# A change to a kernel

A Trainium2 kernel in Tile. Each change is traced through the code before it is run; then its result is given, and at the end why.

## The inputs

From the reference program:

~~~python
D_MODEL = 2048
BATCH = 1
SEQ = 256
DEPTH = 1
MIX_WIDTH = D_MODEL
ATTN_WIDTH = MIX_WIDTH // 2
CONV_WIDTH = MIX_WIDTH - ATTN_WIDTH
DIFF_HEAD_DIM = 64
DIFF_V_DIM = 2 * DIFF_HEAD_DIM
N_DIFF_HEADS = ATTN_WIDTH // DIFF_V_DIM
IN_COLS = 3 * ATTN_WIDTH + 2 * CONV_WIDTH
CONV_KERNEL = 31
D_FF = 5632
ROPE_THETA = 10000.0
Q_BLOCK = 128
RMS_EPS = 1e-6
LN_EPS = 1e-5
FFN_RESIDUAL_WEIGHT = 0.5
N_MOD = 9
POS_OFFSET_MAX = 1024
kernel_name = 'hybrid_diffattn_conformer_macaron_block'
_drawn_inputs = setup_inputs
def setup_inputs(seed: int = 0) -> dict:
    key = jax.random.key(seed)
    ks = jax.random.split(key, 32)
    f32 = jnp.float32
    D, F, L = D_MODEL, D_FF, DEPTH
    def nrm(k, shape, s):
        return jax.random.normal(k, shape, f32) * s
    gate_offset = jnp.repeat(jnp.tile(jnp.array([0.0, 0.0, 1.0], f32), 3), D)
    positions = (jnp.arange(SEQ, dtype=jnp.int32)[None, :]
                 + jax.random.randint(ks[2], (BATCH, 1), 0, POS_OFFSET_MAX, dtype=jnp.int32))
    return {
        'x': nrm(ks[0], (BATCH, SEQ, D), 1.0),
        'c': nrm(ks[1], (BATCH, D), 1.0),
        'positions': positions,
        'w_ada': nrm(ks[3], (L, D, N_MOD * D), 0.1 * D ** -0.5),
        'b_ada': nrm(ks[4], (L, N_MOD * D), 0.02) + gate_offset,
        'ffn1_norm': 1.0 + nrm(ks[5], (L, D), 0.02),
        'ffn1_w_gu': nrm(ks[6], (L, D, 2 * F), D ** -0.5),
        'ffn1_w_down': nrm(ks[7], (L, F, D), F ** -0.5),
        'mix_norm': 1.0 + nrm(ks[8], (L, D), 0.02),
        'w_in': nrm(ks[9], (L, D, IN_COLS), D ** -0.5),
        'q_norm': 1.0 + nrm(ks[10], (L, DIFF_HEAD_DIM), 0.02),
        'k_norm': 1.0 + nrm(ks[11], (L, DIFF_HEAD_DIM), 0.02),
        'lambda_q1': nrm(ks[12], (L, DIFF_HEAD_DIM), 0.1),
        'lambda_k1': nrm(ks[13], (L, DIFF_HEAD_DIM), 0.1),
        'lambda_q2': nrm(ks[14], (L, DIFF_HEAD_DIM), 0.1),
        'lambda_k2': nrm(ks[15], (L, DIFF_HEAD_DIM), 0.1),
        'subln': 1.0 + nrm(ks[16], (L, DIFF_V_DIM), 0.02),
        'conv_w': nrm(ks[17], (L, CONV_KERNEL, CONV_WIDTH), CONV_KERNEL ** -0.5),
        'conv_b': nrm(ks[18], (L, CONV_WIDTH), 0.02),
        'conv_ln_g': 1.0 + nrm(ks[19], (L, CONV_WIDTH), 0.02),
        'conv_ln_b': nrm(ks[20], (L, CONV_WIDTH), 0.02),
        'w_out': nrm(ks[21], (L, MIX_WIDTH, D), MIX_WIDTH ** -0.5),
        'ffn2_norm': 1.0 + nrm(ks[22], (L, D), 0.02),
        'ffn2_w_gu': nrm(ks[23], (L, D, 2 * F), D ** -0.5),
        'ffn2_w_down': nrm(ks[24], (L, F, D), F ** -0.5),
    }
def setup_inputs(seed=0):
    import zlib
    import numpy as np
    out = dict(_drawn_inputs(seed))
    spreads = {}
    factors = {'ffn1_norm': 5.569,
     'mix_norm': 3.45,
     'q_norm': 6.116,
     'k_norm': 6.576,
     'lambda_q2': 200.0,
     'subln': 155.055,
     'conv_b': 14.206,
     'conv_ln_g': 179.092,
     'conv_ln_b': 186.564,
     'ffn2_norm': 29.802,
     'lambda_q1': 3.284}
    for name, (base, spread) in spreads.items():
        noise = np.random.default_rng([zlib.crc32(name.encode()), seed]).standard_normal(out[name].shape)
        drawn = base * np.exp(spread * noise) if base else spread * noise
        out[name] = __import__('jax').numpy.asarray(drawn.astype(out[name].dtype))
    for name, factor in factors.items():
        out[name] = (out[name] * factor).astype(out[name].dtype)
    return out
~~~

## The kernel

This version passes the check below. Parts that the changes do not touch are left out, as marked.

~~~python
from collections import deque
from contextlib import ExitStack, nullcontext
import numpy as np
import concourse.bass as bass
import concourse.tile as tile
from concourse import mybir
from concourse._compat import with_exitstack
F32 = mybir.dt.float32
F32R = mybir.dt.float32r
BF16 = mybir.dt.bfloat16
I32 = mybir.dt.int32
U16 = mybir.dt.uint16
AF = mybir.ActivationFunctionType
ALU = mybir.AluOpType
AX = mybir.AxisListType
P = 128
D = 2048
S = 256
NT = 2
KT = 16
F = 5632
NCH = 22
NFT = 44
H = 8
DH = 64
CK = 31
UNITS = 3
PRE = 3
DVE_COLS = 2
SOONER = 150
AHEAD = 3
EXT = (1,) * 8 + (2,) * 4 + (3,) * 3
LOADS = [(0,), (1,), (2, 3), (4, 5), (6, 7)] + [(c,) for c in range(8, NCH)]
BY_TILE = 5
X_BEHIND = 2
AGAIN = [4, 5, 6]
EARLY = [[3, 8, 9], [4, 5, 6], [7, 10, 11], [12, 13, 14]]
EARLY_3 = [13, 14]
DUE = ((8, 4), (16, 6), (22, 8), (57, 16), (108, 24), (151, 32))
TAPS = (6, 5, 6, 6, 6, 6, 8, 6, 6, 6)
TAPS_OUT = 12
WIDE = tuple(range(CK - 9, CK - 1))
SEVEN = (3, 5, 8, 10, 13, 15, 17)
KEPT = 7
CROSSBAR = {0: False, 96: True}
AHEAD_2 = (1,) * 6 + (2,) * 4 + (3,) * 4
REST_2 = (0, 1, 14, 2, 6, 16, 3, 7, 10, 18, 4, 8, 11, 20, 5, 9, 12, 13)
PAIRS_2 = (14, 16, 18, 20)
RMS_EPS = 1e-6
LN_EPS = 1e-5
LAM_INIT = 0.8 - 0.6 * float(np.exp(-0.3 * 0))
NEG = -1e30
_COLS = {}
def _cols():
    pos = 0
    for name, n in (("c", KT), ("bada", 144), ("ident", P), ("n1", 16), ("nm", 16), ("n2", 16), ("convw", 8 * CK),
                    ("convb", 8), ("lng", 8), ("lnb", 8), ("subln", 1), ("qn", DH), ("kn", DH), ("lam", 4 * DH),
                    ("inv", 32), ("mask", P)):
        _COLS[name] = (pos, n)
        pos += n
    return pos
NCOLS = _cols()
@with_exitstack
def block_kernel(ctx: ExitStack, tc: tile.TileContext, x_in, pos_in, w_ada, small, w_gu1, w_dn1,
                 w_in, w_out, w_gu2, w_dn2, out):
    nc = tc.nc
    const = ctx.enter_context(tc.tile_pool(name="const", bufs=1))
    cbp = ctx.enter_context(tc.tile_pool(name="cbp", bufs=1))
    blkp = ctx.enter_context(tc.tile_pool(name="blkp", bufs=32))
    rawp = ctx.enter_context(tc.tile_pool(name="rawp", bufs=4))
    whp = ctx.enter_context(tc.tile_pool(name="whp", bufs=4))
    wlp = ctx.enter_context(tc.tile_pool(name="wlp", bufs=4))
    tmpp = ctx.enter_context(tc.tile_pool(name="tmpp", bufs=6))
    smp = ctx.enter_context(tc.tile_pool(name="smp", bufs=8))
    dramp = ctx.enter_context(tc.tile_pool(name="dramp", bufs=1, space=bass.MemoryType.DRAM))
    accp = ctx.enter_context(tc.tile_pool(name="accp", bufs=6, space=bass.MemoryType.PSUM))
    tpp = ctx.enter_context(tc.tile_pool(name="tpp", bufs=2, space=bass.MemoryType.PSUM))
    uid = [0]
    def nm(s):
        uid[0] += 1
        return f"{s}_{uid[0]}"
    def blk(shape, dtype=F32):
        return blkp.tile(shape, dtype, tag="blk", name=nm("blk"))
    def tmp(shape, dtype=F32):
        return tmpp.tile(shape, dtype, tag="tmp", name=nm("tmp"))
    def sm(shape, tag="sm"):
        return smp.tile(shape, F32, tag=tag, name=nm(tag))
    def acc_tile(shape=(P, 512)):
        return accp.tile(list(shape), F32, tag="acc", name=nm("acc"))
    def tp_tile(shape=(P, 512)):
        return tpp.tile(list(shape), F32, tag="tp", name=nm("tp"))
    cst = const.tile([P, NCOLS], F32, name="cst")
    pos_i = const.tile([P, NT], I32, name="pos_i")
    xb = [[blk([P, 1024]) for _ in range(2)] for _ in range(NT)]
    def xs(n, t):
        return xb[t][n // 2][:, n % 2 * 512:n % 2 * 512 + 512]
    first_cols = _COLS["nm"][0]
    nc.sync.dma_start(out=cst[:, :first_cols], in_=small[:, :first_cols])
    def load_x(t):
        for h in range(2):
            ld = nc.sync.dma_start(out=xb[t][h], in_=x_in[t * P:(t + 1) * P, h * 1024:(h + 1) * 1024])
        return ld
    load_x(0)
    def col(name):
        p0, n = _COLS[name]
        return cst[:, p0:p0 + n]
    ident = col("ident")
    c_col = const.tile([P, KT], F32, name="c_col")
    identb = const.tile([P, P], BF16, name="identb")
    maskb = const.tile([P, P], BF16, name="maskb")
    half = const.tile([P, 8], F32, name="half")
    nc.gpsimd.memset(half, -0.5)
    nc.scalar.activation(out=c_col, in_=col("c"), func=AF.Silu)
    c_bc = cbp.tile([P, D], F32, tag="c_bc", name="c_bc")
# ... lines 115 to 120 left out
    def rstd_of(ss, n, count, eps):
        nc.vector.tensor_scalar(out=ss, in0=ss, scalar1=1.0 / count, scalar2=eps, op0=ALU.mult, op1=ALU.add)
        nc.gpsimd.tensor_tensor(out=ss, in0=ss, in1=half[:, :n], op=ALU.pow)
    bg = deque()
    def fill(n):
        while n > 0 and bg:
            units, fn = bg.popleft()
            fn()
            n -= units
    def drain():
        fill(1000)
    later = []
    def after_tiles(n, fn):
        later.append([n, fn])
    def tick():
        for e in later:
            e[0] -= 1
        while later and later[0][0] <= 0:
            later.pop(0)[1]()
    def flush():
        while later:
            later.pop(0)[1]()
    ada_cols = {}
    def ada(j):
        g = j // 8
        if g not in ada_cols:
            ada_cols[g] = const.tile([P, 8], F32, name=f"ada{g}")
        raw = rawp.tile([P, D], F32, tag="raw", name=nm("raw"))
        nc.sync.dma_start(out=raw, in_=w_ada[j])
        nc.vector.tensor_tensor_reduce(out=raw, in0=raw, in1=c_bc, scale=1.0, scalar=0.0, op0=ALU.mult,
                                       op1=ALU.add, accum_out=ada_cols[g][:, j % 8:j % 8 + 1])
        n = 2 if j < 32 else 8
        if j % n == n - 1:
            p0, o = _COLS["bada"][0] + j + 1 - n, (j + 1 - n) % 8
            nc.vector.tensor_add(out=ada_cols[g][:, o:o + n], in0=ada_cols[g][:, o:o + n], in1=cst[:, p0:p0 + n])
    ada_next = [2]
    credit = [0.0]
    def ada_until(j):
        while ada_next[0] < j:
            ada(ada_next[0])
            ada_next[0] += 1
    def ada_due(rows):
        r0, j0 = DUE[0]
        for r, j in DUE[1:]:
            if rows <= r:
                ada_until(j0 + int((j - j0) * (rows - r0) / (r - r0)))
                return
            r0, j0 = r, j
        ada_until(j0)
    def ada_share(r, limit):
        credit[0] += r
        while credit[0] >= 1.0:
            credit[0] -= 1.0
            if ada_next[0] < limit:
                ada(ada_next[0])
                ada_next[0] += 1
    mods = {}
    scales = const.tile([P, 3 * KT], F32, name="scales")
    def modulation(base, k, norm):
        if (base, k) not in mods and base > 0:
            ada_until(base + 2 * k // 8 * 8 + 8)
            a = ada_cols[(base + 2 * k) // 8]
            k0 = k // 4 * 4
            G = scales[:, base // 3 + k0:base // 3 + k0 + 4]
            nc.vector.scalar_tensor_tensor(out=G, in0=a[:, 0:8:2], scalar=1.0, in1=col(norm)[:, k0:k0 + 4],
                                           op0=ALU.add, op1=ALU.mult)
            for i in range(4):
                mods[base, k0 + i] = (G[:, i:i + 1], a[:, 2 * i + 1:2 * i + 2])
        elif (base, k) not in mods:
            j = base + 2 * k
            ada_until(j + 2)
            a = ada_cols[j // 8]
            G = scales[:, base // 3 + k:base // 3 + k + 1]
# ... lines 194 to 197 left out
    def first_modulation():
        ada_cols[0] = const.tile([P, 8], F32, name="ada0")
# ... lines 200 to 215 left out
    def gate(base, scale):
# ... lines 217 to 222 left out
        def rest():
            tp = tp_tile()
            nc.tensor.transpose(tp[:KT, :P], g, ident)
            row = tmp([KT, P])
            nc.scalar.copy(out=row, in_=tp[:KT, :P])
            line = dramp.tile([KT, P], F32, name=nm("gate_line"))
            nc.sync.dma_start(out=line, in_=row)
            for pr in range(2):
                b = blk([P, 2, 512])
                src = line[8 * pr:8 * pr + 8, :].rearrange("k p -> (k p)").partition_broadcast(P)
                nc.sync.dma_start(out=b.rearrange("p a b -> p (a b)"), in_=src)
                res.extend((b[:, 0, :], b[:, 1, :]))
# ... lines 235 to 237 left out
    def w_tile(src, held=False, ks=(0, 4), small_raw=False):
        k0, n = ks[0], ks[1] - ks[0]
        src = src.rearrange("p (k n) -> p k n", k=4)
        if not small_raw:
            raw = rawp.tile([P, 4, 512], F32, tag="raw", name=nm("raw"))
            w_dma[0] = nc.sync.dma_start(out=raw[:, :n, :], in_=src[:, k0:k0 + n, :])
        views = {}
        for h in range(0, n, 2):
            m = min(2, n - h)
            if small_raw:
                part = blk([P, 2, 512])
                w_dma[0] = nc.sync.dma_start(out=part[:, :m, :], in_=src[:, k0 + h:k0 + h + m, :])
                rw = part[:, :m, :]
            else:
                rw = raw[:, h:h + m, :]
            hi = blk([P, 2, 512], F32R) if held else whp.tile([P, 2, 512], F32R, tag="whi", name=nm("whi"))
            nc.scalar.copy(out=hi[:, :m, :], in_=rw)
            lo = blk([P, 2, 512], F32R) if held else wlp.tile([P, 2, 512], F32R, tag="wlo", name=nm("wlo"))
            nc.vector.tensor_sub(out=lo[:, :m, :], in0=rw, in1=hi[:, :m, :].bitcast(F32))
            for j in range(m):
                views[k0 + h + j] = (hi[:, j, :], lo[:, j, :])
        return lambda j: views[j]
    def w_first(cs, held):
        n = len(cs)
        raw = blk([P, 2, 512])
        w_dma[0] = nc.sync.dma_start(out=raw[:, :n, :], in_=w_gu1[cs[0]:cs[0] + n, 0].rearrange("c p n -> p c n")[:, :, :512])
        hi = blk([P, 2, 512], F32R) if held else whp.tile([P, 2, 512], F32R, tag="whi", name=nm("whi"))
        lo = blk([P, 2, 512], F32R) if held else wlp.tile([P, 2, 512], F32R, tag="wlo", name=nm("wlo"))
        def split():
            nc.scalar.copy(out=hi[:, :n, :], in_=raw[:, :n, :])
            nc.vector.tensor_sub(out=lo[:, :n, :], in0=raw[:, :n, :], in1=hi[:, :n, :].bitcast(F32))
        return [lambda j, i=i: (hi[:, i, :], lo[:, i, :]) for i in range(n)], split
    def mm3(acc, a, w, start, stop, lo_last=False, more=False):
        ah, al = a
        wh, wl = w
        nc.tensor.matmul(acc, ah, wh, start=start, stop=False, skip_group_check=more)
        if lo_last:
            nc.tensor.matmul(acc, al, wh, start=False, stop=False)
            return nc.tensor.matmul(acc, ah, wl, start=False, stop=stop)
        nc.tensor.matmul(acc, ah, wl, start=False, stop=False, skip_group_check=more)
        return nc.tensor.matmul(acc, al, wh, start=False, stop=stop, skip_group_check=more)
    last_mm = [None]
    def behind(t):
        return tc.issue_after(last_mm[0].ins) if t else nullcontext()
    def mm_tile(accs, w, act, k0, start, stop, ts=(0, 1), ks=(0, 4), more=False):
        for j in range(*ks):
            for t in ts:
                last_mm[0] = mm3(accs[t], act(k0 + j, t), w(j), start and j == ks[0], stop and j == ks[1] - 1,
                                 more=more)
        tick()
    def split_from_psum(tp, hi, lo):
        nc.scalar.copy(out=hi, in_=tp)
        nc.vector.tensor_sub(out=lo, in0=tp, in1=hi.bitcast(F32))
    def square_sum(n, t, dst, vec=False):
        q = tmp([P, 512])
        if vec:
            nc.vector.tensor_tensor_reduce(out=q, in0=xs(n, t), in1=xs(n, t), scale=1.0, scalar=0.0,
                                           op0=ALU.mult, op1=ALU.add, accum_out=dst[:, t, n:n + 1])
            return
        nc.scalar.activation(out=q, in_=xs(n, t), func=AF.Square, accum_out=dst[:, t, n:n + 1])
    class Norm:
        def __init__(self, base, norm, ss_, dve_cols=2):
            self.base, self.norm, self.ss, self.dve_cols = base, norm, ss_, dve_cols
            self.r = [None] * NT
            self.hh, self.hl = [None] * 4, [None] * 4
            self.done = set()
            self.open = {}
        def rstd(self, t):
            r = sm([P, 1], "rstd")
            nc.vector.tensor_reduce(out=r, in_=self.ss[:, t, :], axis=AX.X, op=ALU.add)
            rstd_of(r, 1, D, RMS_EPS)
            self.r[t] = r
        def begin(self, kb, t, vec):
            if self.r[t] is None:
                self.rstd(t)
            if self.hh[kb] is None:
                self.hh[kb], self.hl[kb] = blk([P, 4, S], F32R), blk([P, 4, S], F32R)
            xn = tmp([P, 512])
            if vec:
                nc.vector.tensor_scalar(out=xn, in0=xs(kb, t), scalar1=self.r[t], scalar2=None, op0=ALU.mult)
            else:
                nc.scalar.activation(out=xn, in_=xs(kb, t), func=AF.Identity, scale=self.r[t])
            return xn
        def transposed(self, xn):
            tp = tp_tile((P, 4, P))
            for j in range(4):
                nc.tensor.transpose(tp[:, j, :], xn[:, j * P:(j + 1) * P], ident)
            return tp, tmp([P, 4, P])
        def tile(self, src, hf, dst):
            k, ts = dst
            G, SH = modulation(self.base, k, self.norm)
            hi = self.hh[k // 4][:, k % 4, ts]
            nc.scalar.activation(out=hi, in_=src, func=AF.Identity, scale=G, bias=SH)
            nc.vector.tensor_scalar(out=hf, in0=src, scalar1=G, scalar2=SH, op0=ALU.mult, op1=ALU.add)
            self.last = nc.vector.tensor_sub(out=self.hl[k // 4][:, k % 4, ts], in0=hf, in1=hi.bitcast(F32))
        def begin_first(self):
            self.hh[0], self.hl[0] = blk([P, 4, S], F32R), blk([P, 4, S], F32R)
            tps = [tp_tile((P, 2, S)) for _ in range(2)]
            self.raws = [tps[j // 2][:, j % 2, :] for j in range(4)]
        def begin_sums(self, t):
            self.done.add((0, t))
            for n in range(4):
                square_sum(n, t, self.ss, n % 2 == 1)
            self.rstd(t)
        def begin_norm(self, t):
            self.xn = tmp([P, 512])
            nc.scalar.activation(out=self.xn, in_=xs(0, t), func=AF.Identity, scale=self.r[t])
        def begin_transposes(self, t):
            for j in range(4):
                nc.tensor.transpose(self.raws[j][:, t * P:(t + 1) * P], self.xn[:, j * P:(j + 1) * P], ident)
        def piece(self, kb, t, fine=False):
            if (kb, t) in self.done:
                return
            self.done.add((kb, t))
            xn = self.begin(kb, t, fine)
            if fine:
                tp, hf = self.transposed(xn)
                for j in range(4):
                    self.tile(tp[:, j, :], hf[:, j, :], (4 * kb + j, slice(t * P, (t + 1) * P)))
                return
            self.open[kb, t] = xn
            after_tiles(1, lambda: self.complete(kb, t))
        def complete(self, kb, t):
            if (kb, t) not in self.open:
# ... lines 362 to 365 left out
            for j in range(4):
                G, SH = modulation(self.base, 4 * kb + j, self.norm)
# ... lines 368 to 373 left out
            nc.vector.tensor_sub(out=lo, in0=hf, in1=hi.bitcast(F32))
        def act(self, k, t):
            self.complete(k // 4, t)
            sl_ = (slice(None), k % 4, slice(t * P, (t + 1) * P))
            return self.hh[k // 4][sl_], self.hl[k // 4][sl_]
    HOLD = 3
    HOLD_DN = 3
    def down_strassen(w_dn, aT, a_act, gate_of, evac_last, share, pend, finish):
        order = ((0, 0), (0, 1), (1, 0), (1, 1))
        kept = {}
        in_c_bc = cbp.tile([P, 2, 2, 4, P], F32R, tag="c_bc", name="in_c_bc")
# ... lines 385 to 412 left out
        def split(src, n):
            hi = whp.tile([P, 2, 512], F32R, tag="whi", name=nm("whi"))
            lo = wlp.tile([P, 2, 512], F32R, tag="wlo", name=nm("wlo"))
            nc.scalar.copy(out=hi[:, :n, :], in_=src)
            nc.vector.tensor_sub(out=lo[:, :n, :], in0=src, in1=hi[:, :n, :].bitcast(F32))
            return [(hi[:, i, :], lo[:, i, :]) for i in range(n)]
# ... lines 419 to 421 left out
        for np_ in range(2):
            seven = [None] * 4
            held = []
            def place(i, np_=np_):
                t, n = order[i][0], 2 * np_ + order[i][1]
                return t, n, xs(n, t)
            def final(i, acc, place=place):
                t, n, xt = place(i)
                m = tmp([P, 512])
                nc.vector.tensor_mul(out=m, in0=acc, in1=gbc[n])
                nc.vector.tensor_add(out=xt, in0=xt, in1=m)
            def store(i, place=place):
                t, n, xt = place(i)
                nc.sync.dma_start(out=out[t * P:(t + 1) * P, n * 512:(n + 1) * 512], in_=xt)
            for c in range(NCH):
# ... lines 437 to 440 left out
                if c in SEVEN:
                    raw = rawp.tile([P, 4, 512], F32, tag="raw", name=nm("raw"))
                    nc.sync.dma_start(out=raw, in_=w_dn[np_, c].rearrange("p (k n) -> p k n", k=4))
                    s1, s2, s3, s4 = sums_of(c)
                    (b11,) = split(raw[:, 0:1, :], 1)
                    b21, b22 = split(raw[:, 2:4, :], 2)
                    nc.vector.tensor_sub(out=raw[:, 0:2, :], in0=raw[:, 1:4:2, :], in1=raw[:, 0:2, :])
                    t1, t3 = split(raw[:, 0:2, :], 2)
                    nc.vector.tensor_sub(out=raw[:, 3, :], in0=raw[:, 3, :], in1=raw[:, 0, :])
                    nc.vector.tensor_sub(out=raw[:, 2, :], in0=raw[:, 2, :], in1=raw[:, 3, :])
                    t4, t2 = split(raw[:, 2:4, :], 2)
                    go, end = c == SEVEN[0], c == SEVEN[-1]
                    if go:
                        if np_ == 0:
                            seven = [acc_tile(), acc_tile(), tp_tile(), tp_tile()]
                        else:
                            seven = [acc_tile() for _ in range(4)]
                    mm3(seven[0], a_act(2 * c, 0), b11, go, end)
                    mm3(plain[0], a_act(2 * c + 1, 0), b21, False, False)
                    mm3(plain[1], s4, b22, False, False)
# ... lines 461 to 465 left out
                    if end:
# ... lines 467 to 471 left out
                        def step_1(u=u, p5=p5):
                            nc.vector.tensor_add(out=u[1], in0=p5, in1=u[4])
                        def step_2(u=u, p7=p7):
                            nc.vector.tensor_add(out=u[2], in0=p7, in1=u[4])
                        def step_3(u=u, p5=p5):
                            nc.vector.tensor_add(out=u[3], in0=p5, in1=u[2])
                        def add(i, u=u):
                            t, n, xt = place(i)
                            nc.vector.tensor_mul(out=u[i], in0=u[i], in1=gbc[n])
                            nc.vector.tensor_add(out=xt, in0=xt, in1=u[i])
                        if last_pair:
                            todo += [lambda: (step_1(), add(0), add(1)), lambda: (step_2(), step_3(), add(2)),
                                     lambda: add(3)]
                        else:
                            todo += [step_1, step_2, step_3]
# ... lines 487 to 503 left out
            if np_ == 0:
                while todo:
                    todo.pop(0)()
                def done(i, acc, u, place=place):
                    t, n, xt = place(i)
                    nc.vector.tensor_add(out=u, in0=acc, in1=u)
                    nc.vector.tensor_mul(out=u, in0=u, in1=gbc[n])
                    nc.vector.tensor_add(out=xt, in0=xt, in1=u)
                    nc.sync.dma_start(out=out[t * P:(t + 1) * P, n * 512:(n + 1) * 512], in_=xt)
                todo += [lambda p=plain, u=u: (done(0, p[0], u[0]), done(1, p[1], u[1])),
                         lambda p=plain, u=u: (done(2, p[2], u[2]), done(3, p[3], u[3]))]
                plain = [acc_tile(), acc_tile(), tp_tile(), tp_tile()]
                continue
# ... lines 517 to 534 left out
            a11, a21, a12, a22 = full[:, 0, :P], full[:, 0, P:], full[:, 1, :P], full[:, 1, P:]
            q = tmp([P, 4, P])
            nc.vector.tensor_add(out=q[:, 0], in0=a21, in1=a22)
            nc.vector.tensor_sub(out=q[:, 1], in0=q[:, 0], in1=a11)
            nc.vector.tensor_sub(out=q[:, 2], in0=a11, in1=a21)
            nc.vector.tensor_sub(out=q[:, 3], in0=a12, in1=q[:, 1])
            hi, lo = keep[:, 0], keep[:, 1]
            nc.scalar.copy(out=hi, in_=q)
            nc.vector.tensor_sub(out=lo, in0=q, in1=hi.bitcast(F32))
            res.append([(hi[:, i], lo[:, i]) for i in range(4)])
        return res
    def pair_first(w_gu, c, pc, act, sums, banks, room):
        raws = []
        for n in range(2):
            raw = rawp.tile([P, 4, 512], F32, tag="raw", name=nm("raw"))
            w_dma[0] = nc.sync.dma_start(out=raw, in_=w_gu[c + n, pc].rearrange("p (k n) -> p k n", k=4))
            raws += [raw[:, 0:2, :], raw[:, 2:4, :]]
        b11, b21, b12, b22 = raws
        c11, c21, c12, c22 = banks
        def split(src, own=False):
            hi = blk([P, 2, 512], F32R) if own else whp.tile([P, 2, 512], F32R, tag="whi", name=nm("whi"))
            lo = blk([P, 2, 512], F32R) if own else wlp.tile([P, 2, 512], F32R, tag="wlo", name=nm("wlo"))
            nc.scalar.copy(out=hi, in_=src)
            nc.vector.tensor_sub(out=lo, in0=src, in1=hi.bitcast(F32))
            return hi, lo
        def times(acc, a, w, start=False):
            for j in range(2):
                mm3(acc, a(j), (w[0][:, j, :], w[1][:, j, :]), start and j == 0, j == 1, more=not start)
        def kept(acc):
            u = tmp([P, 512])
            nc.scalar.copy(out=u, in_=acc)
            return u
        k0 = 4 * pc
        t2 = blk([P, 2, 512])
        nc.vector.tensor_sub(out=b12, in0=b12, in1=b11)
        nc.vector.tensor_sub(out=t2, in0=b22, in1=b12)
        times(c22, lambda j: act(k0 + j, 0), split(b11, room), True)
        u11 = kept(c22)
        nc.vector.tensor_sub(out=b11, in0=t2, in1=b11)
        times(c12, lambda j: sums[j][0], split(b12, room), True)
        u22 = kept(c12)
        times(c22, lambda j: sums[j][1], split(t2))
        u12 = kept(c22)
        nc.vector.tensor_sub(out=t2, in0=b21, in1=t2)
        times(c21, lambda j: act(k0 + 2 + j, 1), split(t2), True)
        times(c11, lambda j: act(k0 + 2 + j, 0), split(b21), True)
        times(c22, lambda j: sums[j][2], split(b11))
        u21 = kept(c22)
        times(c12, lambda j: sums[j][3], split(b22))
        tick()
        tick()
        return [u11, u21, u12, u22]
    xd = dramp.tile([P, NT, 2, 1024], F32, name="x_kept")
    def spill(i):
        if i < 2 * NT:
            nc.sync.dma_start(out=xd[:, i // 2, i % 2], in_=xb[i // 2][i % 2])
    def fetch(h):
        for t in range(NT):
            xb[t][h] = blk([P, 1024])
            nc.sync.dma_start(out=xb[t][h], in_=xd[:, t, h])
    def ffn(st, w_gu, w_dn, gate_base, ada_a, ada_b, nxt, again, early, early_3):
        base = st.base
        act = st.act
        rows = [0]
        def ada_a_share(n):
            rows[0] += n
            if base == 0:
                ada_due(rows[0])
            else:
                ada_share(ada_a[0] * n / 4, ada_a[1])
        parts = [None] * NCH
        last_part = [None]
        def stage_a(c, w, accs, ts, n=4):
            mm_tile(accs, w, act, 0, True, True, ts, (0, n))
            if parts[c] is None:
                parts[c] = blk([P, NT, 512])
            for t in ts:
                last_part[0] = nc.scalar.copy(out=parts[c][:, t, :], in_=accs[t])
        def pieces(after=None):
            for kb in range(1, 4 if after and not any(e < 4 for e in ext) else 3):
                if ada_next[0] >= base + 8 * kb + 8:
                    with tc.issue_after(after.ins) if after else nullcontext():
                        for t in range(NT):
                            st.piece(kb, t)
        ext = [4] * NCH
        start_of = [0] * NCH
        if not st.done:
            begun = [0]
            ws = {}
            def load(i):
                cs = LOADS[i]
                if ext[cs[0]] == 1:
                    views, split = w_first(cs, X_BEHIND < i < BY_TILE)
                    ws.update(zip(cs, views))
                    if i < BY_TILE:
                        return split
                    split()
                else:
                    ws[cs[0]] = w_tile(w_gu[cs[0], 0], False, (0, ext[cs[0]]), ext[cs[0]] < 4)
            def begin_ready():
                while begun[0] < 4 and base + 2 * begun[0] + 2 <= ada_next[0]:
                    st.tile(st.raws[begun[0]], tmp([P, S]), (begun[0], slice(0, S)))
                    begun[0] += 1
            for c in range(NCH):
                ext[c] = EXT[c] if c < len(EXT) else 4
            st.begin_first()
            st.begin_sums(0)
# ... lines 642 to 644 left out
            begun[0] = 1
            split = []
            for i in range(BY_TILE):
                split.append(load(i))
                if i == X_BEHIND:
                    with tc.issue_after(w_dma[0].ins):
                        w_dma[0] = load_x(1)
                rows[0] += len(LOADS[i])
            last_load = w_dma[0]
            def first(t):
                st.tile(st.raws[0][:, t * P:(t + 1) * P], tmp([P, P]), (0, slice(t * P, (t + 1) * P)))
            def products(i, t):
                for c in LOADS[i]:
                    acc = acc_tile()
                    mm3(acc, act(0, t), ws[c](0), True, True, i > 0 and t == 0)
                    if parts[c] is None:
                        parts[c] = blk([P, NT, 512])
                    last_part[0] = nc.scalar.copy(out=parts[c][:, t, :], in_=acc)
            with tc.manual_schedule(engines={mybir.EngineType.Activation, mybir.EngineType.DVE, mybir.EngineType.PE}):
                split[0]()
                first(0)
                split[1]()
                split[2]()
                products(0, 0)
                products(1, 0)
                st.begin_sums(1)
                split[3]()
                products(2, 0)
                st.begin_norm(1)
                split[4]()
                products(3, 0)
                st.begin_transposes(1)
# ... lines 677 to 681 left out
                for i in range(BY_TILE):
# ... lines 683 to 685 left out
                    if i == 3:
                        begin_ready()
            for i in range(BY_TILE, len(LOADS) + AHEAD):
                if i < len(LOADS):
                    if i > BY_TILE:
                        with tc.issue_after(st.last.ins):
                            load(i)
                    with tc.issue_after(w_dma[0].ins), tc.issue_after(st.last.ins):
                        ada_a_share(ext[LOADS[i][0]] * len(LOADS[i]))
                        begin_ready()
                if i >= BY_TILE + AHEAD:
# ... lines 697 to 701 left out
        else:
            first = [(c, w_tile(w_gu[c, 0], c > 0), [acc_tile() for _ in range(NT)]) for c in range(3)]
            for t in range(NT):
                for c, w, accs in first:
# ... lines 706 to 708 left out
            for c, n in enumerate(AHEAD_2):
# ... lines 710 to 713 left out
                for pc in range(n):
                    ada_until(base + 8 * pc + 8)
                    pieces(last_part[0] if ada_next[0] >= base + 32 else None)
                    w = w_tile(w_gu[c, pc])
                    mm_tile(accs, w, act, 4 * pc, pc == 0, pc == n - 1)
                    ada_a_share(4)
                    pieces(last_part[0] if ada_next[0] >= base + 32 else None)
# ... lines 721 to 724 left out
        def segments(c, first, last):
            left = [(0, (ext[c], 4))] if first == 0 and ext[c] < 4 else []
            return left + [(pc, (0, 4)) for pc in range(max(first, 1) if base == 0 else first, last)]
        def add_part(c, accs):
            for t in range(NT):
                nc.vector.tensor_add(out=parts[c][:, t, :], in0=accs[t], in1=parts[c][:, t, :])
        for g in again:
            n = 4 - ext[g]
            w = w_tile(w_gu[g, 0], False, (ext[g], 4))
            accs = [acc_tile() for _ in range(NT)]
            mm_tile(accs, w, act, 0, True, True, (0, 1), (ext[g], 4))
            ext[g] = 4
            add_part(g, accs)
            ada_a_share(n)
            pieces(last_part[0])
        for i_g, g in enumerate(early):
# ... lines 741 to 745 left out
            for c in g:
                accs[c] = [acc_tile() for _ in range(NT)]
                begun_[c] = ext[c] < 4
                if ext[c] < 4:
                    w = w_tile(w_gu[c, 0], False, (ext[c], 4))
                    mm_tile(accs[c], w, act, 0, True, False, (0, 1), (ext[c], 4))
                    ada_a_share(4 - ext[c])
                    ext[c] = 4
                    pieces(last_part[0])
            for c in g:
                upto = 3 if c in early_3 else 2
                for pc in range(1, upto):
                    ada_until(base + 8 * pc + 8)
                    pieces(last_part[0])
                    w = w_tile(w_gu[c, pc])
                    mm_tile(accs[c], w, act, 4 * pc, pc == 1 and not begun_[c], pc == upto - 1)
                    ada_a_share(4)
                add_part(c, accs[c])
                start_of[c] = upto
        aT = [None] * NCH
        def finish(c, accs, us=None):
            p = parts[c] or blk([P, NT, 512])
            m = tmp([P, NT, 256]) if CROSSBAR[base] else p[:, :, 256:]
            for t in range(NT):
                gu = p[:, t, :] if us or parts[c] else accs[t]
                if us or parts[c]:
                    nc.vector.tensor_add(out=gu, in0=accs[t], in1=us[t] if us else gu)
                nc.scalar.activation(out=p[:, t, :256], in_=gu[:, :256], func=AF.Silu)
                nc.vector.tensor_mul(out=m[:, t, :], in0=p[:, t, :256], in1=gu[:, 256:])
# ... lines 775 to 777 left out
                               in_=m.rearrange("p t f -> p (t f)").bitcast(U16).rearrange("p (f b) -> p b f", b=2))
            def rest():
                if CROSSBAR[base]:
                    nc.sync.dma_start_transpose(out=turned.rearrange("p (j s) -> p j s", s=P), in_=planes)
                    after_tiles(2, joined)
                    return
                tp = tp_tile((P, 2, S))
                for t in range(NT):
                    for i in range(2):
                        nc.tensor.transpose(tp[:, i, t * P:(t + 1) * P], m[:, t, i * P:(i + 1) * P], ident)
                halves(tp)
            def joined():
                src = p[:, 0, :].rearrange("p (i t s) -> p i t s", i=2, t=NT)
                nc.scalar.copy(out=src.bitcast(U16).rearrange("p i t (s b) -> p b t i s", b=2),
                               in_=turned.rearrange("p (b t i s) -> p b t i s", b=2, t=NT, i=2))
                halves(src.rearrange("p i t s -> p i (t s)"))
            def halves(src):
                a = blk([P, 2, 2, S], F32R)
                split_from_psum(src, a[:, 0], a[:, 1])
                aT[c] = a
            after_tiles(1, rest)
        groups = [[0, 1, 2]] + [[c] for c in range(3, NCH)] if base == 0 else [[c] for c in REST_2]
        pend = []
        pairs = 0
        for i_g, g in enumerate(groups):
            if base > 0 and i_g == 1:
                ada_until(base + 32)
                pieces(last_part[0])
                for t in range(NT):
                    st.complete(3, t)
                sums = pair_sums(st.hh[3], st.hl[3])
            if base > 0 and g[0] in PAIRS_2:
                c = g[0]
                banks = [acc_tile(), acc_tile()]
                banks += [tp_tile(), tp_tile()] if pairs % 2 else [acc_tile(), acc_tile()]
                pairs += 1
                us = pair_first(w_gu, c, 3, act, sums, banks, pairs < len(PAIRS_2))
                for pc in range(start_of[c], 3):
                    for n in range(2):
                        w = w_tile(w_gu[c + n, pc])
                        mm_tile(banks[2 * n:2 * n + 2], w, act, 4 * pc, False, pc == 2, more=True)
                        ada_share(ada_b[0], ada_b[1])
                        while pend:
                            finish(*pend.pop(0))
                        if parts[c] and pc == start_of[c]:
                            for t in range(NT):
                                u = parts[c + n][:, t, :]
                                nc.vector.tensor_add(out=u, in0=us[2 * n + t], in1=u)
                                us[2 * n + t] = u
                for n in range(2):
                    pend.append((c + n, banks[2 * n:2 * n + 2], us[2 * n:2 * n + 2]))
                continue
            accs = {c: [acc_tile() for _ in range(NT)] for c in g}
            for i, (pc, ks) in enumerate(segments(g[0], start_of[g[0]], 4)):
                ada_until(base + 8 * pc + 8)
                pieces(last_part[0])
                for c in g:
                    w = w_tile(w_gu[c, pc], False, ks)
                    mm_tile(accs[c], w, act, 4 * pc, i == 0, pc == 3, (0, 1), ks)
                    ext[c] = 4
                    if len(g) > 1:
                        ada_a_share(ks[1] - ks[0])
                        pieces(last_part[0])
                    else:
                        ada_share(ada_b[0], ada_b[1])
                    if i == 0:
                        while pend:
                            finish(*pend.pop(0))
            for c in g:
                pend.append((c, accs[c]))
        def a_act(k, t):
            a = aT[k // 2]
            return a[:, 0, k % 2, t * P:(t + 1) * P], a[:, 1, k % 2, t * P:(t + 1) * P]
        gbc = None
        def evac_last(n, acc, t, g):
            for h in range(2):
                cs = slice(256 * h, 256 * h + 256)
                m = tmp([P, 256])
                nc.vector.tensor_mul(out=m, in0=acc[:, cs], in1=g[:, cs])
                nc.vector.tensor_add(out=xs(n, t)[:, cs], in0=xs(n, t)[:, cs], in1=m)
                nc.sync.dma_start(out=out[t * P:(t + 1) * P, n * 512 + 256 * h:n * 512 + 256 * h + 256],
                                  in_=xs(n, t)[:, cs])
        def evac(n, accs, ts=(0, 1)):
            for t in ts:
                m = tmp([P, 512])
                nc.vector.tensor_mul(out=m, in0=accs[t], in1=gbc[n])
                nc.vector.tensor_add(out=xs(n, t), in0=xs(n, t), in1=m)
                square_sum(n, t, nxt.ss)
        if nxt is None:
            down_strassen(w_dn, aT, a_act, lambda: gate(gate_base, 0.5), evac_last, lambda: ada_share(*ada_b),
                          pend, finish)
            return
        prev = None
        for n in range(4):
# ... lines 872 to 891 left out
            if held:
                if nxt is not None:
                    ada_until(nxt.base + 32)
                for t in range(NT):
# ... lines 896 to 899 left out
                    if nxt is not None:
                        nxt.piece(0, t, True)
            prev = (n, accs)
    gcs = {}
    nlam = const.tile([P, 1], F32, name="nlam")
    sl = const.tile([P, 1], F32, name="sl")
    lsum = const.tile([P, 2], F32, name="lsum")
    def attention_constants():
        nc.vector.tensor_copy(out=identb, in_=ident)
        nc.vector.tensor_copy(out=maskb, in_=col("mask"))
        pos_f = const.tile([P, NT], F32, name="pos_f")
        nc.vector.tensor_copy(out=pos_f, in_=pos_i)
        ang = const.tile([P, NT, 32], F32, name="ang")
# ... lines 913 to 938 left out
        for name, sc in (("qn", 0.125), ("kn", 1.0)):
            g = col(name)
            gc = const.tile([P, NT, DH], F32, name=f"gc_{name}")
            gs = const.tile([P, NT, DH], F32, name=f"gs_{name}")
# ... lines 943 to 962 left out
    st = norm_m
    act = st.act
    uT = [None] * 4
    ytile = [blk([P, 4, S]) for _ in range(2)]
    def conv_tap(cc, i, j):
        ct = 2 * cc + i
        y = ytile[ct // 4][:, ct % 4, :]
        p0 = _COLS["convw"][0] + ct * CK + j
        w = cst[:, p0:p0 + 1]
        d = CK - 1 - j
        u = uT[cc][:, i, :S - d]
        if d == 0:
            b0 = _COLS["convb"][0] + ct
            nc.scalar.activation(out=y, in_=u, func=AF.Identity, scale=w, bias=cst[:, b0:b0 + 1])
        else:
            nc.vector.scalar_tensor_tensor(out=y[:, d:], in0=u, scalar=w, in1=y[:, d:], op0=ALU.mult, op1=ALU.add)
    def conv_wide(b, j):
        d = CK - 1 - j
        pr = blk([P, 4, S])
        for i in range(4):
            p0 = _COLS["convw"][0] + (4 * b + i) * CK + j
            nc.scalar.activation(out=pr[:, i, d:], in_=uT[2 * b + i // 2][:, i % 2, :S - d], func=AF.Identity,
                                 scale=cst[:, p0:p0 + 1])
        nc.vector.tensor_add(out=ytile[b][:, :, d:], in0=pr[:, :, d:], in1=ytile[b][:, :, d:])
    def conv_chunk(cc, accs):
        us = []
        for t in range(NT):
            sg = tmp([P, 256])
            nc.scalar.activation(out=sg, in_=accs[t][:, 256:], func=AF.Sigmoid)
            u = tmp([P, 256])
            nc.vector.tensor_mul(out=u, in0=accs[t][:, :256], in1=sg)
            us.append(u)
        def rest():
            tp = tp_tile((P, 2, S))
            for t in range(NT):
                for i in range(2):
                    nc.tensor.transpose(tp[:, i, t * P:(t + 1) * P], us[t][:, i * P:(i + 1) * P], ident)
            uT[cc] = blk([P, 2, S])
            nc.scalar.copy(out=uT[cc], in_=tp)
            if cc % 2:
                for i in range(2):
                    bg.append((0, lambda i=i: conv_tap(cc, i, CK - 1)))
                for j in WIDE:
                    bg.append((3, lambda j=j: conv_wide(cc // 2, j)))
            for j in reversed(range(CK)):
                for i in range(2):
                    if j not in WIDE and not (cc % 2 and j == CK - 1):
                        bg.append((1, lambda i=i, j=j: conv_tap(cc, i, j)))
        after_tiles(1, rest)
    qT, kz, vv, rq_of = {}, {}, {}, {}
    def qk_chunk(name, g, accs):
# ... lines 1014 to 1022 left out
        def transposed(t, A):
            tp = tp_tile((P, 4, P))
            Af = A.rearrange("p h d -> p (h d)")
            for i in range(4):
                nc.tensor.transpose(tp[:, i, :], Af[:, i * P:(i + 1) * P], ident)
            ts = slice(t * P, (t + 1) * P)
            if name == "q":
                nc.scalar.copy(out=dst[:, :, ts], in_=tp)
            else:
                nc.scalar.copy(out=dst[0][:DH, :, ts], in_=tp[:DH])
                nc.scalar.copy(out=dst[1][DH:, :, ts], in_=tp[DH:])
        for t in range(NT):
# ... lines 1035 to 1042 left out
            A = tmp([P, 8, DH])
            nc.vector.tensor_mul(out=A, in0=a3, in1=gc[:, t, :].unsqueeze(1).to_broadcast([P, 8, DH]))
            B = tmp([P, 8, DH])
# ... lines 1046 to 1051 left out
            if name == "k":
                for i in range(8):
                    nc.scalar.activation(out=A[:, i, :], in_=A[:, i, :], func=AF.Identity, scale=rs[:, i:i + 1])
            after_tiles(1, lambda t=t, A=A: transposed(t, A))
    def v_chunk(g, accs):
        v = blk([P, NT, 512])
        for t in range(NT):
            nc.scalar.copy(out=v[:, t, :], in_=accs[t])
        vv[g] = v
# ... lines 1061 to 1065 left out
    def attn_probs(g, qb, hh_):
        nk = qb + 1
        sc = acc_tile((P, 2, S))
        for m in range(2):
            for kb in range(nk):
                o = sc[:, m, kb * P:(kb + 1) * P]
                nc.tensor.matmul(o, qT[g][:, hh_, qb * P:(qb + 1) * P], kz[g][m][:, hh_, kb * P:(kb + 1) * P],
                                 start=True, stop=kb != qb)
                if kb == qb:
                    nc.tensor.matmul(o, identb, maskb, start=False, stop=True)
        nmax = sm([P, 2], "nmax")
        nc.vector.tensor_reduce(out=nmax, in_=sc[:, :, :nk * P], axis=AX.X, op=ALU.max, negate=True)
        rq = rq_of[g, qb][:, 2 * hh_:2 * hh_ + 2]
        nc.vector.tensor_mul(out=nmax, in0=nmax, in1=rq)
        pr = tmp([P, 2, S])
        sums = sm([P, 2], "sums")
        for m in range(2):
            nc.scalar.activation(out=pr[:, m, :nk * P], in_=sc[:, m, :nk * P], func=AF.Exp, bias=nmax[:, m:m + 1],
                                 scale=rq[:, m:m + 1], accum_out=sums[:, m:m + 1])
        nc.vector.reciprocal(out=sums, in_=sums)
        nc.vector.tensor_mul(out=sums[:, 1:2], in0=sums[:, 1:2], in1=nlam)
        nc.scalar.activation(out=pr[:, 1, :nk * P], in_=pr[:, 1, :nk * P], func=AF.Identity, scale=sums[:, 1:2])
        nc.vector.scalar_tensor_tensor(out=pr[:, 0, :nk * P], in0=pr[:, 0, :nk * P], scalar=sums[:, 0:1],
                                       in1=pr[:, 1, :nk * P], op0=ALU.mult, op1=ALU.add)
        def rest():
            tp = tp_tile((P, 2, P))
            for kb in range(nk):
                nc.tensor.transpose(tp[:, kb, :], pr[:, 0, kb * P:(kb + 1) * P], ident)
            if hh_ == 0:
                aTs_of[g, qb] = blk([P, 4, 2, P])
            nc.scalar.copy(out=aTs_of[g, qb][:, hh_, :nk, :], in_=tp[:, :nk, :])
            aTs_done.add((g, qb, hh_))
# ... lines 1098 to 1118 left out
            def rest():
                tp2 = tp_tile((P, 4, P))
                for i in range(4):
                    nc.tensor.transpose(tp2[:, i, :], on[:, i, :], ident)
                if mh[g] is None:
                    mh[g], ml[g] = blk([P, 4, S], F32R), blk([P, 4, S], F32R)
                ts = slice(qb * P, (qb + 1) * P)
                hi = mh[g][:, :, ts]
                nc.scalar.activation(out=hi, in_=tp2, func=AF.Identity, scale=sl)
                nc.vector.scalar_tensor_tensor(out=ml[g][:, :, ts], in0=tp2, scalar=sl, in1=hi.bitcast(F32),
                                               op0=ALU.mult, op1=ALU.subtract)
                m_parts[g] += 1
            after_tiles(1 + g, rest)
    def conv_ln():
        ones = tmp([P, 1])
        nc.gpsimd.memset(ones, 1.0 / 1024.0)
        def channel_mean(src):
# ... lines 1136 to 1141 left out
            def mean():
                m = tp_tile((P, NT))
                for t in range(NT):
                    nc.tensor.matmul(m[:, t:t + 1], s1[:, t * P:(t + 1) * P], ones, start=True, stop=True)
                return m
            return mean
        def spread(v):
            r = tp_tile((P, S))
            for t in range(NT):
                nc.tensor.transpose(r[:, t * P:(t + 1) * P], v[:, t:t + 1].to_broadcast([P, P]), ident)
            return r
        def sooner(stage, arg):
            with tc.high_priority(offset=SOONER):
                stage(arg)
        def stage1():
            summed = channel_mean(ytile)
            after_tiles(1, lambda: sooner(stage2, summed))
        def stage2(summed):
            mv = sm([P, NT], "rv")
            nc.vector.tensor_copy(out=mv, in_=summed())
            mean = spread(mv)
            sqs = []
            for b in range(2):
                nc.vector.tensor_sub(out=ytile[b], in0=ytile[b], in1=mean.unsqueeze(1).to_broadcast([P, 4, S]))
                q = blk([P, 4, S])
                nc.scalar.activation(out=q, in_=ytile[b], func=AF.Square)
                sqs.append(q)
            summed = channel_mean(sqs)
            after_tiles(1, lambda: sooner(stage3, summed))
        def stage3(summed):
            rv = sm([P, NT], "rv")
            nc.vector.tensor_scalar(out=rv, in0=summed(), scalar1=LN_EPS, scalar2=None, op0=ALU.add)
            nc.gpsimd.tensor_tensor(out=rv, in0=rv, in1=half[:, :NT], op=ALU.pow)
            after_tiles(1, lambda: sooner(stage4, rv))
        def stage4(rv):
            rs = spread(rv)
            for b in range(2):
                nc.vector.tensor_mul(out=ytile[b], in0=ytile[b], in1=rs.unsqueeze(1).to_broadcast([P, 4, S]))
                g0, b0 = _COLS["lng"][0] + 4 * b, _COLS["lnb"][0] + 4 * b
                for i in range(4):
                    nc.scalar.activation(out=ytile[b][:, i, :], in_=ytile[b][:, i, :], func=AF.Silu,
                                         scale=cst[:, g0 + i:g0 + i + 1], bias=cst[:, b0 + i:b0 + i + 1])
                mh[2 + b], ml[2 + b] = blk([P, 4, S], F32R), blk([P, 4, S], F32R)
                nc.scalar.copy(out=mh[2 + b], in_=ytile[b])
                nc.vector.tensor_sub(out=ml[2 + b], in0=ytile[b], in1=mh[2 + b].bitcast(F32))
                m_parts[2 + b] = NT
# ... lines 1188 to 1243 left out
    def attention_step(n):
        for _ in range(n):
            if probs:
                attn_probs(*probs.popleft())
            elif avq:
                attn_av(*avq.popleft())
    def m_act(k, t):
        return mh[k // 4][:, k % 4, t * P:(t + 1) * P], ml[k // 4][:, k % 4, t * P:(t + 1) * P]
    def evac_out(n, accs, ts=(0, 1)):
        for t in ts:
            m = tmp([P, 512])
            nc.vector.tensor_mul(out=m, in0=accs[t], in1=gbc[n])
            nc.vector.tensor_add(out=xs(n, t), in0=xs(n, t), in1=m)
            square_sum(n, t, norm2.ss)
    accs = {}
    def out_tile(n, pc, w, start, stop):
        if start:
            accs[n] = [acc_tile() for _ in range(NT)]
        mm_tile(accs[n], w, m_act, 4 * pc, start, stop)
# ... lines 1263 to 1281 left out
    held = [(pc, w_tile(w_out[3, pc], True)) for pc in range(1, 4)]
# ... lines 1283 to 1292 left out
def _f(a):
    return np.ascontiguousarray(a)
def _layout(inputs):
    g = {k: np.asarray(v) for k, v in inputs.items()}
    def cols(v, n):
        return v.reshape(n, P).T
# ... lines 1299 to 1306 left out
    def rep(v):
        return np.broadcast_to(v.reshape(1, -1), (P, v.size))
# ... lines 1309 to 1320 left out
    def tiles(w, cols_list):
        k = w.shape[0]
        w4 = w.reshape(k // 512, 4, P, -1)
        res = np.empty((len(cols_list), k // 512, P, 4, 512), w.dtype)
        for i, cl in enumerate(cols_list):
            o = 0
            for a, b in cl:
                res[i, :, :, :, o:o + b - a] = w4[..., a:b].transpose(0, 2, 1, 3)
                o += b - a
        return res.reshape(len(cols_list), k // 512, P, 2048)
# ... lines 1331 to 1343 left out
def kernel(**inputs):
# ... lines 1345 to 1348 left out
    for name, a in _layout(inputs).items():
        arrays[f"in_{name}_dram"] = a
        args.append(nc.dram_tensor(f"in_{name}_dram", a.shape, mybir.dt.from_np(a.dtype), kind="ExternalInput").ap())
    o = nc.dram_tensor("out_0_dram", (S, D), F32, kind="ExternalOutput").ap()
# ... lines 1353 to 1357 left out
~~~

## The check

Each version is built for the chip and then run in the instruction-level simulator with its race detector on. The run must end, and the outputs must be finite and agree with the reference within bounds. A version can fail by a data race, a semaphore race, a deadlock, NaN or inf, wrong values, a read of memory that it has not written, or a refusal by the build. The simulator fills memory that was never written with NaN and refuses most reads of bytes that still belong to an earlier tile. Tile gives a tile its slot at its first write; tiles of one tag take their slots in the order in which the code first writes them, while other ready work may be reordered; a deadlock over slots is found when the kernel is built.

## Change 1, to the kernel above

~~~diff
--- before.py
+++ after.py
@@ -44,8 +44,9 @@
 KEPT = 7
 CROSSBAR = {0: False, 96: True}
 AHEAD_2 = (1,) * 6 + (2,) * 4 + (3,) * 4
-REST_2 = (0, 1, 14, 2, 6, 16, 3, 7, 10, 18, 4, 8, 11, 20, 5, 9, 12, 13)
-PAIRS_2 = (14, 16, 18, 20)
+REST_2 = (6, 10, 14, 7, 0, 11, 16, 8, 2, 12, 18, 9, 4, 20, 13)
+PAIRS_2 = (0, 2, 4, 14, 16, 18, 20)
+ROOM_2 = (2, 2, 2, 1, 0, 0, 0)
 RMS_EPS = 1e-6
 LN_EPS = 1e-5
 LAM_INIT = 0.8 - 0.6 * float(np.exp(-0.3 * 0))
@@ -568,10 +569,10 @@
         t2 = blk([P, 2, 512])
         nc.vector.tensor_sub(out=b12, in0=b12, in1=b11)
         nc.vector.tensor_sub(out=t2, in0=b22, in1=b12)
-        times(c22, lambda j: act(k0 + j, 0), split(b11, room), True)
+        times(c22, lambda j: act(k0 + j, 0), split(b11, room > 0), True)
         u11 = kept(c22)
         nc.vector.tensor_sub(out=b11, in0=t2, in1=b11)
-        times(c12, lambda j: sums[j][0], split(b12, room), True)
+        times(c12, lambda j: sums[j][0], split(b12, room > 1), True)
         u22 = kept(c12)
         times(c22, lambda j: sums[j][1], split(t2))
         u12 = kept(c22)
@@ -811,7 +812,7 @@
                 banks = [acc_tile(), acc_tile()]
                 banks += [tp_tile(), tp_tile()] if pairs % 2 else [acc_tile(), acc_tile()]
                 pairs += 1
-                us = pair_first(w_gu, c, 3, act, sums, banks, pairs < len(PAIRS_2))
+                us = pair_first(w_gu, c, 3, act, sums, banks, ROOM_2[pairs - 1])
                 for pc in range(start_of[c], 3):
                     for n in range(2):
                         w = w_tile(w_gu[c + n, pc])
~~~

### Trace

1. Hunks in order.
   - Constants: `REST_2` is reordered to 15 groups. `PAIRS_2` gains 0, 2 and 4. `ROOM_2` is new, with one entry per pair.
   - `pair_first`: `room` becomes a count. `split(b11, room > 0)` and `split(b12, room > 1)` choose tag `blk` or `whi`/`wlo`.
   - `ffn`: the call passes `ROOM_2[pairs - 1]`.

2. Coverage. The pairs give 0–5 and 14–21. The singles are 6, 10, 7, 11, 8, 12, 9 and 13. That is 22 chunks, each once. `pairs` is already incremented at the call, so the index runs 0 to 6 over seven entries.

3. Is `sums` ready for the first pair? It is made at `i_g == 1`, after `ada_until(base + 32)` and `st.complete(3, t)`. The first pair, 14, is at `i_g` 2 as before. Group 0 is now chunk 6, and its segments call `ada_until` and `pieces` for their own `pc`. Ready.

4. Pairs with earlier parts make `if parts[c] and pc == start_of[c]` live. `AHEAD_2` gives chunks 0–5 one part. The assignment to `start_of` is left out; the extents imply 1.
   - Pair 0 then runs pc 1 and 2, and `pair_first` supplies pc 3, so nothing is counted twice.
   - At pc 1, n=0 adds `us[0]`, `us[1]` into `parts[0]`; n=1 adds `us[2]`, `us[3]` into `parts[1]`.
   - The banks are c11, c21, c12, c22 and the returned list is u11, u21, u12, u22, so the indices match.
   - `finish` has `p = parts[c]`, and `gu` and `us[t]` are the same view: an in-place add at equal addresses, then SiLU and the multiply. The last pair with parts, 4, follows the same path.

5. PSUM accumulation. In each of the four banks the first product has `start=True`; later `mm_tile` calls pass `False`, and pc 2 adds last. The Trainium skill's PSUM page says a non-first matmul adds where the bit is set. Each bank is a whole 2 KiB tile, so no other group's `first_mm` clears its bits. The copy by `kept` and later matmuls on that bank touch one tile, which Tile orders.

6. PSUM slots: six `acc`, two `tp`. Even-numbered pairs (14, 16, 18, 20) take four `acc`; pairs 0, 2 and 4 take two `acc` and two `tp`. A single before a four-`acc` pair gives 2 + 4 = 6.
   - New adjacency: pair 20 directly follows pair 4. Pair 4 holds two `acc` and two `tp` until pair 20's first `mm_tile`. Pair 20 needs four `acc`: total six, no wait cycle.
   - Chunk 13 then takes two beside pair 20's four: six. `CROSSBAR[96]` is true, so `finish` opens no `tp`.

7. `tmp` slots: six. Does pair 4 followed by 20 exhaust them? Pair 4's four `u` tiles are last read by its adds into `parts`, before pair 20. Pair 20 then holds four `u`, and finishing 4 and 5 adds two `m`: six.
   - The homes of `planes` and `turned` are left out in `finish`. If both drew from `tmp`, 4 + planes + m would be tight and a first-write order could block. `joined` reuses `p[:, 0, :]`, and `p` has two 2 KiB halves, but the printed lines do not settle this.

8. `blk` slots: 32. The hi/lo norm tiles take 8. `pair_sums` probably takes 2 (its allocation is left out). Parts or outputs take 14, plus one per finished chunk of 14–21. `x` is presumed spilled; that call is also left out.
   - Pair 14: 24 + `t2` + 4 own = 29.
   - Pairs 0 and 16: 26 + 5 = 31.
   - Pair 2, room 1: 28 + 3 = 31.
   - Pair 18, room 0: 28 + 1 = 29.
   - Pairs 4 and 20: 30 + 1 = 31.

9. Transition tiles: `halves` needs `a` while `p` lives. In pair 4, `joined` for 18 and 19 runs at the second `tick()` call: `a` of 18 is the 32nd slot, and `a` of 19 waits for `t2` or `p` of 18. Neither release depends on `a` of 19, so there is no cycle. The old pair 18 counted 28 + 5 = 33 by the same tally; it works because b11's own tiles free before b12's last. The new figures are no tighter.

10. With room 1 `split` takes `whi`/`wlo` for `b12`, with room 0 for `b11` too. At room 0 there are seven allocations over four slots. Each tile is last read by the `times` call beside its split, so the fifth waits on completed products only. Engines and dtypes are unchanged.

11. End of the list: 20 and 21 finish in chunk 13's only segment, so their `rest` and `joined` fall into `down_strassen`. They are needed at c = 20 and 21, and `SEVEN` ends at 17. The ticks there are left out, but 13 was already handed over the same way.

12. `ada_share` calls fall by six, since chunks 0–5 lose pc 3 tiles. Whether `gate` catches up before `in_c_bc` takes the `c_bc` slot is in left-out lines. This is a residual deadlock risk.

13. Weighing: no certain fault appears. The riskiest new access is the in-place use of `parts[c + n]` as `us`, closed by `us[2 * n + t] = u` and `finish`'s `gu = p[:, t, :]`. The residual risk is a slot deadlock in unseen lines. The forecast is a pass.

Verdict before the run: it passes the check (chance of passing: 75 in 100).

### Result

The version passed the check. It also gave the right result on a Trainium2 chip.

## Why change 1 passed

A near version deadlocked:

~~~text
DeadlockException: Deadlock detected!
Tile blk_2271_12261 (needed by I-12263, InstTensorTensor from kernel.py::558) is waiting for a slot of tag 'blk' of pool 'blkp' (bufs=32); all of that tag's slots are held by blk_1657_9042, blk_1658_9043, blk_1711_9334, blk_1720_9377, blk_1721_9378, blk_1724_9383, blk_1786_9722, blk_1801_9803, blk_1802_9804, blk_1876_10215, blk_1877_10216, blk_1880_10221, blk_1898_10323, blk_1901_10333, blk_1942_10514, blk_1960_10632, blk_2013_10888, blk_2014_10892, blk_2037_11048, blk_2078_11234, blk_2079_11238, blk_2097_11356, blk_2151_11616, blk_2152_11620, blk_2175_11777, blk_2215_11960, blk_2216_11964, bl [cut]
[cut]
~~~

From that version to this one:

~~~diff
--- before.py
+++ after.py
@@ -47,4 +47,5 @@
 REST_2 = (6, 10, 14, 7, 0, 11, 16, 8, 2, 12, 18, 9, 4, 20, 13)
 PAIRS_2 = (0, 2, 4, 14, 16, 18, 20)
+ROOM_2 = (2, 2, 2, 1, 0, 0, 0)
 RMS_EPS = 1e-6
 LN_EPS = 1e-5
@@ -569,8 +570,8 @@
         nc.vector.tensor_sub(out=b12, in0=b12, in1=b11)
         nc.vector.tensor_sub(out=t2, in0=b22, in1=b12)
-        times(c22, lambda j: act(k0 + j, 0), split(b11, room), True)
+        times(c22, lambda j: act(k0 + j, 0), split(b11, room > 0), True)
         u11 = kept(c22)
         nc.vector.tensor_sub(out=b11, in0=t2, in1=b11)
-        times(c12, lambda j: sums[j][0], split(b12, room), True)
+        times(c12, lambda j: sums[j][0], split(b12, room > 1), True)
         u22 = kept(c12)
         times(c22, lambda j: sums[j][1], split(t2))
@@ -812,5 +813,5 @@
                 banks += [tp_tile(), tp_tile()] if pairs % 2 else [acc_tile(), acc_tile()]
                 pairs += 1
-                us = pair_first(w_gu, c, 3, act, sums, banks, pairs < len(PAIRS_2))
+                us = pair_first(w_gu, c, 3, act, sums, banks, ROOM_2[pairs - 1])
                 for pc in range(start_of[c], 3):
                     for n in range(2):
~~~

The easiest place to break is tag `blk` of pool `blkp` with its 32 slots. The near version made `room` true for six of seven pairs, so `split(b11, room)` and `split(b12, room)` took four `blk` tiles besides `t2`.

Counting back from the diff header, the blamed InstTensorTensor is `nc.vector.tensor_sub(out=lo, ...)` inside `split`. The waiting tile is therefore an own `lo`; the message does not name the pair. Pair 4 fits: 30 slots held (8 norm, 14 parts or outputs, six for 14 to 19, an assumed 2 for `pair_sums`), then `t2` is 31, `hi` of `b11` 32, its `lo` 33. `hi` is freed only by the products that also need `lo`, and `t2` is read later, so nothing frees a slot. Pair 2 would reach 33 only at `lo` of `b12`, when `b11`'s tiles can already go.

`ROOM_2 = (2, 2, 2, 1, 0, 0, 0)` with `room > 0` and `room > 1` keeps every pair's own peak at 31 or below by that tally; pairs 18, 4 and 20 use `whp` and `wlp`. The deciding rule, that a tile waits for a free slot among the tag's `bufs`, comes from the message; the counts come from the code.

The trace in hindsight. Steps 8 and 9 decide it: recounted, the peaks are 29, 31, 31, 31, 29, 31, 31 in pair order 14, 0, 16, 2, 18, 4, 20, and the `a` tiles of 18 and 19 wait only on tiles that earlier work frees. Step 10's seven allocations and step 12's drop of six calls also recount correctly.

Step 8 rests on an assumed two slots for `pair_sums` and a presumed spill of `x`; step 4 infers `start_of`; steps 7, 11 and 12 leave doubts to unseen lines. The pass settles the `planes`/`turned` slot doubt and the `c_bc` doubt for this version. Step 13 named the in-place `parts` access as riskiest, though the near run shows the `blk` budget was the tighter edge.

To carry over. When a change adds passes through a helper that takes slots from a shared tag, tally held tiles at each call. Check whether a split's hi and lo must both be held before either can be freed.
